# A change to a kernel

A Trainium2 kernel in raw Bass. Each change is traced through the code before it is run; then its result is given, and at the end why.

## The inputs

From the reference program:

~~~python
D_MODEL = 1024
BATCH = 1
SEQ = 1024
DEPTH = 2
DEC_BATCH = 8
DEC_SEQ = 8
PAST_LEN = 8192
PAGE_SIZE = 128
GLA_HEADS = 4
GLA_DK = 32
GLA_DV = 64
GLA_WIDTH = GLA_HEADS * GLA_DV
GLA_LOWRANK = 16
GLA_GATE_TAU = 16.0
GLA_CHUNK = 32
LRU_WIDTH = 256
LRU_BLOCKS = 4
LRU_BLOCK_W = LRU_WIDTH // LRU_BLOCKS
CONV_WIDTH = 4
LRU_C = 8.0
MLA_HEADS = 8
MLA_NOPE = 64
MLA_ROPE = 32
MLA_V = 64
MLA_WIDTH = MLA_HEADS * MLA_V
MLA_Q_LORA = 256
MLA_KV_LORA = 128
ROPE_THETA = 10000.0
ATTN_Q_BLOCK = 128
MIX_WIDTH = GLA_WIDTH + LRU_WIDTH + MLA_WIDTH
D_FF = -(-8 * D_MODEL // (3 * 256)) * 256
DEEPNORM_ALPHA = (2.0 * DEPTH) ** 0.25
DEEPNORM_BETA = (8.0 * DEPTH) ** -0.25
IN_SIZES = (GLA_HEADS * GLA_DK, GLA_HEADS * GLA_DK, GLA_WIDTH, GLA_WIDTH, GLA_LOWRANK,
            LRU_WIDTH, LRU_WIDTH, MLA_Q_LORA, MLA_KV_LORA, MLA_ROPE)
IN_COLS = sum(IN_SIZES)
kernel_name = 'hybrid_gla_rglru_mla_deepnorm_adaln_step'
~~~

The reference program's inputs, by name, type and shape:

~~~text
x_prompt: float32 [1, 1024, 1024]
x_sample: float32 [8, 8, 1024]
c_prompt: float32 [1, 1024]
c_sample: float32 [8, 1024]
state_gla: float32 [2, 8, 4, 32, 64]
state_lru: float32 [2, 8, 256]
state_conv: float32 [2, 8, 3, 256]
cache_ckv: float32 [2, 640, 128, 128]
cache_krope: float32 [2, 640, 128, 32]
page_table: int32 [8, 64]
ln_in_g: float32 [1024]
ln_in_b: float32 [1024]
w_ada: float32 [2, 1024, 6144]
b_ada: float32 [2, 6144]
w_in: float32 [2, 1024, 1712]
gla_w_gate: float32 [2, 16, 128]
gla_b_gate: float32 [2, 128]
gla_norm_g: float32 [2, 64]
lru_conv_w: float32 [2, 4, 256]
lru_conv_b: float32 [2, 256]
lru_w_a: float32 [2, 4, 64, 64]
lru_b_a: float32 [2, 256]
lru_w_x: float32 [2, 4, 64, 64]
lru_b_x: float32 [2, 256]
lru_lambda: float32 [2, 256]
mla_q_norm_g: float32 [2, 256]
mla_w_uq: float32 [2, 256, 8, 96]
mla_kv_norm_g: float32 [2, 128]
mla_w_uk: float32 [2, 128, 8, 64]
mla_w_uv: float32 [2, 128, 8, 64]
w_out: float32 [2, 1024, 1024]
ln1_g: float32 [2, 1024]
ln1_b: float32 [2, 1024]
ffn_w_gu: float32 [2, 1024, 5632]
ffn_w_down: float32 [2, 2816, 1024]
ln2_g: float32 [2, 1024]
ln2_b: float32 [2, 1024]
~~~

## The kernel

This version passes the check below. Parts that the changes do not touch are left out, as marked.

~~~python
from contextlib import ExitStack
import numpy as np
import concourse.bass as bass
from concourse import mybir
F32 = mybir.dt.float32
BF16 = mybir.dt.bfloat16
F32R = mybir.dt.float32r
I32 = mybir.dt.int32
ALU = mybir.AluOpType
ACT = mybir.ActivationFunctionType
AX = mybir.AxisListType
P = 128
D = 1024
KD = D // P
DEPTH = 2
assert DEPTH == 2
TP = 1024
SB, ST = 8, 8
TS = SB * ST
T = TP + TS
# ... lines 21 to 26 stand in the diff
TAU = 16.0
GC = 32
LRU_C = 8.0
H, NOPE, ROPE, VD = 8, 64, 32, 64
HALF = ROPE // 2
QL, L = 256, 128
ROPE_THETA = 10000.0
DFF = 2816
NF = DFF // P
ALPHA = (2.0 * DEPTH) ** 0.25
SCALE = (NOPE + ROPE) ** -0.5
NEG = -1e30
NPG = PAST // PAGE
KT_N = PAST // P
NCH = 4
CT = 768
CA = 512
CB = LOWRANK + QL + L + ROPE
B_DQ, B_KV, B_KR = LOWRANK, LOWRANK + QL, LOWRANK + QL + L
Q_ADA, Q_LN1G, Q_LN1B, Q_LN2G, Q_LN2B = 0, 48, 56, 64, 72
Q_CW, Q_CB, Q_BA, Q_BX, Q_LAM, Q_N = 80, 88, 90, 92, 94, 96
M_SH1, M_SC1, M_G1, M_SH2, M_SC2, M_G2 = 0, 8, 16, 24, 32, 40
C_ID, C_GP, C_LP, C_MP, C_GS, C_LS, C_MS, C_BD = 0, 128, 388, 516, 644, 780, 844, 908
C_CM, C_ONE, C_SM, C_RT, C_RC, C_CS, C_RM, C_SEL, C_II, C_N = 1164, 1292, 1420, 1932, 2220, 3308, 3820, 3828, 3837, 3901
def up(n):
    return -(-n // 32) * 32
def rows(blk):
    return P if blk < SMP else TS
def constants(n_phys):
    c = np.zeros((P, C_N), np.float32)
    c[:, C_ID:C_ID + P] = np.eye(P)
    i = np.arange(P)
    for n, ch, g, l, m in ((P, GC, C_GP, C_LP, C_MP), (TS, ST, C_GS, C_LS, C_MS)):
        t = i[:n]
        same = t[:, None] // ch == t[None, :] // ch
        tri = same & (t[:, None] <= t[None, :])
        ref = same & (t[:, None] % ch <= ch // 2 - 1)
        c[:n, g:g + n] = (tri * 1.0 - ref * 1.0) / TAU
        c[:n, g + n:g + 2 * n] = tri / TAU
        c[:n, g + 2 * n:g + 2 * n + n // ch] = (t[:, None] // ch == np.arange(n // ch)[None, :]) / TAU
        c[:n, l:l + n] = (same & (t[:, None] > t[None, :])) / TAU
        c[:n, m:m + n] = tri
    for h in range(H_GLA):
        c[DK * h:DK * h + DK, C_BD + DV * h:C_BD + DV * h + DV] = 1.0
    c[:, C_CM:C_CM + P] = np.where(i[:, None] < i[None, :], NEG, 0.0)
    c[:, C_ONE:C_ONE + P] = 1.0
    ks = np.arange(TS)
# ... lines 74 to 92 left out
def build(nc, a, out, n_phys):
    ctx = ExitStack()
    with ctx:
        base0 = -(-nc.sbuf_base // 64) * 64
        def at(name, off, shape, dt=F32):
            return nc.alloc_sbuf_tensor_at(name, shape, dt, offset=base0 + off)[:]
# ... lines 99 to 117 left out
        TMPF = at("ffn_sample_tmp", o, [P, 2, TS]); o += up(2 * TS * 4)
        KRT = at("kr_sampleT", o, [ROPE, TS]); o += up(TS * 4)
        o_small = o
# ... lines 121 to 129 left out
        TOKA = at("gv_gg", o, [P, NBLK, CA]); o += up(NBLK * CA * 4)
# ... lines 131 to 143 left out
        def sem(name):
            s = held[-1].enter_context(nc.semaphore(name))
            taken.append(s.num)
# ... lines 147 to 157 left out
        def run(stage, *args):
            with ExitStack() as own:
                held.append(own)
# ... lines 161 to 175 left out
        def group_norm(name, zr, g_col, b_col, sh, sc, added, beside=False, md=None):
# ... lines 177 to 197 left out
            def back(pe, g, c):
                t0, w = GROUPS[g]
# ... lines 200 to 237 left out
            def keep(eng, par, g, c):
                t0, w = GROUPS[g]
# ... lines 240 to 256 left out
                        back(pe, g, c)
            def on_act(act, g, step):
                if g == 0 and step == 4:
                    act.wait_ge(xd, 1)
                if step < 3:
                    root(act, 3 * g + step)
                if 1 <= step <= 3:
                    norm(act, 3 * g + step - 1)
                if step >= 4:
                    keep(act, 0, g, 2 * (step - 4))
            def on_dve(dve, lk, g, step):
                if step < 3:
                    stats(dve, lk, 3 * g + step)
                if 1 <= step <= 3:
                    scale(dve, lk, 3 * g + step - 1)
                if step >= 4:
                    keep(dve, 1, g, 2 * (step - 4) + 1)
            def params(dve):
                dve.tensor_scalar(PRM[:, g_col:g_col + 16], PRM[:, g_col:g_col + 16], ALPHA, None, ALU.mult).then_inc(xd, 1)
                dve.wait_ge(xd, 1)
            def samples(dve):
                hs = HT[:, :, TP:T].rearrange("p c (b t) -> p c b t", b=SB)
                xs = XT[:, :, TP:T].rearrange("p c (b t) -> p c b t", b=SB)
                dve.wait_ge(ea, 12)
                dve.wait_ge(ed, 12)
                dve.tensor_tensor(hs, xs, bc(ADA[:, sc:sc + KD, 1:9], ST), ALU.mult).then_inc(pm, 1)
                dve.wait_ge(pm, 1)
                ins = dve.tensor_tensor(hs, hs, bc(ADA[:, sh:sh + KD, 1:9], ST), ALU.add)
                if md is not None:
                    ins.then_inc(md[1], 1)
            def last_kept(eng):
                eng.wait_ge(ea, 12)
                eng.wait_ge(ed, 12)
            return on_pe, on_act, on_dve, params, samples, last_kept
        def modulate_prompt(eng, c, sh, sc):
            i, o = XT[:, c, 0:TP], HT[:, c, 0:TP]
            s, b = ADA[:, sc + c, 0:1], ADA[:, sh + c, 0:1]
            if eng is nc.scalar or c % 2 == 0:
                eng.activation(o, i, ACT.Identity, bias=b, scale=s)
            else:
                eng.tensor_scalar(o, i, s, b, ALU.mult, ALU.add)
        def modulate_samples(eng, done, sh, sc):
            for c in range(KD):
                hs = HT[:, c, TP:T].rearrange("p (b t) -> p b t", b=SB)
                xs = XT[:, c, TP:T].rearrange("p (b t) -> p b t", b=SB)
                eng.tensor_tensor(hs, xs, bc(ADA[:, sc + c, 1:9], ST), ALU.mult).then_inc(done, 1)
            eng.wait_ge(done, KD)
# ... lines 304 to 311 stand in the diff
            if wp < w:
                tmp = tmp[:, c % 2, :]
                lk(eng.tensor_tensor(tmp.rearrange("p (b t) -> p b t", b=SB),
                                     ps[:, wp:w].rearrange("p (b t) -> p b t", b=SB),
                                     bc(ADA[:, gate + c, 1:9], ST), ALU.mult))
                ins = eng.tensor_tensor(XT[:, c, TP:T], XT[:, c, TP:T], tmp, ALU.add)
            ins.then_inc(done, 1)
        def three_passes(pe, o, wh, wl, xh, xl, first, last):
            wh, wl, xh, xl = (v.bitcast(F32R) for v in (wh, wl, xh, xl))
            pe.matmul(o, wh, xh, start=first, stop=False)
            pe.matmul(o, wh, xl, start=False, stop=False)
            return pe.matmul(o, wl, xh, start=False, stop=last)
        def ada_vectors(eng, done, ps, n_m):
            eng.tensor_tensor(ADA[:, 0:n_m], ps[:, 0:n_m * 9].rearrange("p (m n) -> p m n", n=9),
                              bc(PRM[:, Q_ADA:Q_ADA + n_m], 9), ALU.add).then_inc(done, 1)
            eng.wait_ge(done, 1)
            for m in (M_SC1, M_SC2)[0:1 if n_m <= M_SC2 else 2]:
                eng.tensor_scalar(ADA[:, m:m + 8, :], ADA[:, m:m + 8, :], 1.0, 1.0 / ALPHA, ALU.add,
                                  ALU.mult).then_inc(done, 1)
        def of(name, at=None):
            v = a[name] if name in a else out[name]
            names = "abcdefg"[:len(v.shape) - 1]
            return v[bass.ds(layer[0] if at is None else at, 1)].rearrange(f"o {' '.join(names)} -> (o {names[0]}) {' '.join(names[1:])}")
        layer = [None]
        NA1 = 4
        o = r1 + up(NBLK * D * 4)
        WADA = at("w_ada_first", o, [P, NA1, 4, KD, P]); o += NA1 * 4 * KD * P * 4
        AV1 = at("ada_rows_first", o, [P, NA1, 512]); o += NA1 * 512 * 4
        assert o <= end
        def ada_quarter(pe, acc, src, k):
            j = k % 4
            return pe.matmul(acc[32 * j:32 * j + 9], CTT[:, k, :], src, start=(k < 4), stop=(k >= 4))
        WAN = at("w_ada_pair", o_ht + 4 * T * 4, [P, 2, 2, KD, P])
        AEV = at("ada_rows", (end - 1024) // 32 * 32, [P, 256])
        ADA_PAIRS, ADA_BLK = 24, 3
        def ada_row(m):
            return None if m < M_G1 else DEPTH - 1 - layer[0]
        def ada_load(eng, pairs, s_aw, s_aa):
            for q, p in enumerate(pairs):
                if q >= 2:
                    eng.wait_ge(s_aa, q - 1)
                eng.dma_start(WAN[:, q % 2], of("w_ada", ada_row(2 * p))[2 * p:2 * p + 2].rearrange(
                    "m p k n -> p m k n")).then_inc(s_aw[q % 2], 16)
        def ada_turn(pe, p):
            for m in (2 * p, 2 * p + 1):
                ins = pe.matmul(bank(7)[:, m * 9:m * 9 + 9], AEV[:, (m % 2) * P:(m % 2) * P + P],
                                CST[:, C_SEL:C_SEL + 9], start=True, stop=True)
# ... lines 359 to 384 left out
        o_thi = (o_small, o_in + 2 * KD * P * 4, o_in + 3 * KD * P * 4)
# ... lines 386 to 388 left out
        KRN = at("kr_turned", o_small + KD * P * 4, [P, NBLK, ROPE])
        assert o_small + KD * P * 4 + NBLK * ROPE * 4 <= r1
# ... lines 391 to 398 left out
        def stage_in():
# ... lines 400 to 402 left out
            s_ev = (sem("in_read_act"), sem("in_read_dve"))
            items = [("B", b, 0) for b in range(NBLK)] + [("A", b, 0) for b in range(NBLK)]
            GT0, NT = len(items), 6
            items += [("T", m, n) for m in range(NT) for n in range(3)]
# ... lines 407 to 412 left out
            with nc.Block() as block:
                @block.sync
                def _(sp):
# ... lines 416 to 418 left out
                    sp.dma_start(PRM[:, 0:Q_ADA + M_G1], of("params")[:, 0:Q_ADA + M_G1]).then_inc(s_p, 16)
                    sp.dma_start(PRM[:, Q_ADA + M_G1:Q_ADA + 48],
                                 of("params", ada_row(M_G1))[:, Q_ADA + M_G1:Q_ADA + 48]).then_inc(s_p, 16)
# ... lines 422 to 435 left out
                def _(pe):
                    def part(g, k):
                        kind, i, n = items[g]
                        first, last = k == 0, k == KD - 1
                        if kind == "T":
                            t0, w = GROUPS[n]
# ... lines 442 to 454 left out
                    for g in range(8, len(items)):
                        kind, i, n = items[g]
                        pe.wait_ge(s_ev[g % 2], (g - 8) // 2 + 1)
# ... lines 458 to 464 left out
                def read(eng, par, g):
# ... lines 466 to 471 left out
                    kind, i, n = items[g]
                    eng.wait_ge(s_mm, g + 1)
                    ps = bank(g % 8)
                    if kind == "A":
                        ins = put(TOKA[0:rows(i), i, :], ps[0:rows(i), 0:CA])
                    elif kind == "B":
                        ins = put(TOKB[0:rows(i), i, :], ps[0:rows(i), 0:CB])
                    else:
                        t0, w = GROUPS[n]
                        wp = min(t0 + w, TP) - t0
                        if i == 0:
                            ins = put(GQT[:, t0:t0 + w], ps[:, 0:w], DK ** -0.5)
                        elif i == 1:
                            ins = put(GKT[:, t0:t0 + w], ps[:, 0:w])
                        elif i >= 4:
                            eng.wait_ge(s_mn, 1)
                            ins = put(LG[:, i - 4, t0:t0 + w], ps[:, 0:w])
                        else:
                            ins = put(LXP[:, i - 2, 3 + t0:3 + t0 + wp], ps[:, 0:wp])
                            if wp < w:
                                ins = put(LXS[:, i - 2, :, 3:3 + ST],
                                          ps[:, wp:w].rearrange("p (b t) -> p b t", b=SB))
                    ins.then_inc(s_ev[par], 1)
                @block.scalar
                def _(act):
# ... lines 497 to 499 left out
                    def latent_squares(step):
                        if step == 0:
                            act.wait_ge(s_mz, 1)
                            act.wait_ge(s_ev[0], NBLK - NBLK // 2)
                            act.wait_ge(s_ev[1], NBLK // 2)
# ... lines 505 to 522 left out
                    for g in range(len(items)):
# ... lines 524 to 531 left out
                def _(dve):
# ... lines 533 to 536 left out
                    def kr_rope():
# ... lines 538 to 542 left out
                        dve.wait_ge(s_ev[0], NBLK - NBLK // 2)
                        dve.wait_ge(s_ev[1], NBLK // 2)
# ... lines 545 to 550 left out
                    def latent_norm(g):
# ... lines 552 to 563 left out
                        for blk in {27: range(0, 5), 29: range(5, NBLK)}.get(g, ()):
# ... lines 565 to 577 left out
                    for g in range(len(items)):
# ... lines 579 to 593 left out
        o = o_small
# ... lines 595 to 620 left out
        GN = at("gla_norm_g", o_small + 2880, [P, DV])
        assert o_small + 2880 + 256 <= r1
# ... lines 623 to 628 left out
        def stage_gla():
# ... lines 630 to 656 left out
            with nc.Block() as block:
# ... lines 658 to 677 left out
                def _(pool):
# ... lines 679 to 701 left out
                    gate = TOKA[:, :, 256:512].rearrange("p b (h v) -> p b h v", h=H_GLA)
                    for h in range(H_GLA):
                        ins = pool.tensor_tensor(gate[:, :, h, :], gate[:, :, h, :],
# ... lines 705 to 712 left out
                def _(pe):
# ... lines 714 to 792 left out
                    def lru_gates(c, w):
                        pe.wait_ge(s_xc, c + 1)
                        for i, (t0, n) in enumerate(GROUPS):
# ... lines 796 to 832 left out
                def turned(eng, copy, par, done):
                    for g in range(par, len(turns), 2):
# ... lines 835 to 837 left out
                        copy(HT[:, c, b0 * P:b0 * P + w], bank(g % 3)[:, 0:w]).then_inc(done, 1)
                @block.scalar
                def _(act):
# ... lines 841 to 852 left out
                    for g in range(len(GCHUNKS)):
                        v, ps = gate_tmp(g)
                        act.wait_ge(s_gp, g + 1)
                        ins = act.activation(v, ps, ACT.Abs)
# ... lines 857 to 899 left out
                    def sigmoids(c, w):
                        dst, b = ((LR[:, c], Q_BA), (LI[c], Q_BX))[w]
                        for i, (t0, n) in enumerate(GROUPS):
# ... lines 903 to 1119 left out
        HP = H // 2
# ... lines 1121 to 1137 left out
        RTMP = at("rope_tmp", o_small, [P, 384])
        NM = at("mla_neg_max", o_small + 1536, [P, 2])
        SUMS = at("mla_sums", o_small + 1568, [P, 4])
        def stage_mla_prompt():
# ... lines 1142 to 1157 left out
            QORD = (7, 0, 6, 1, 5, 2, 4, 3)
            def probs(i):
                return (PRS if i // 2 % 2 else PRL)[:, i % 2]
            items = [(hp, qb, f) for hp in range(HP) for qb in QORD for f in range(2)]
            NI, PER = len(items), 2 * SMP
# ... lines 1163 to 1167 left out
            for hp in range(1, HP):
                for j in range(NPJ):
                    pj_at.setdefault((hp - 1) * PER + 5 + j, []).append((hp, j))
# ... lines 1171 to 1175 left out
            def before(i):
                return max([x for x in range(i) if pbank(x) == pbank(i)], default=None)
            tb = []
            t_of = {}
            for i, (hp, qb, f) in enumerate(items):
                for j0 in range(0, qb + 1, 4):
                    t_of.setdefault(i, []).append(len(tb))
                    tb.append((i, j0, min(4, qb + 1 - j0)))
            def blocks(g):
                return range(4 * g, min(4 * g + 4, NBLK))
            with nc.Block() as block:
# ... lines 1187 to 1199 left out
                def _(pool):
# ... lines 1201 to 1207 left out
                    for n, i in enumerate(on_pool):
                        hp, j = order[i]
                        _, g, f = proj[j]
                        t0, w = GROUPS[g]
# ... lines 1212 to 1224 left out
                def _(pe):
# ... lines 1226 to 1246 left out
                    def project(i):
# ... lines 1248 to 1254 left out
                        ps = bank(pbank(i))
                        if kind == "q":
                            t0, w = GROUPS[n]
                            for k in range(2):
                                ins = pe.matmul(ps[:, 0:w], WUQ[:, k, 2 * hp + f, :], QNT[:, k, t0:t0 + w],
                                                start=(k == 0), stop=(k == 1))
                        elif kind == "k":
                            ins = pe.matmul(ps, (WUK0, WUK1)[hp // 2][:, (hp % 2) * P:(hp % 2) * P + P],
                                            CKT[:, n * 512:n * 512 + 512], start=True, stop=True)
                        else:
                            pe.wait_ge(s_pa, hp * NPJ + proj.index(("q", 2, f)) + 1)
                            ins = pe.matmul(ps[:, 0:TS], WUKT[:, 2 * hp + f, :], QT[0:NOPE, 2 * (hp % 2) + f, TP:T],
                                            start=True, stop=True)
                        ins.then_inc(s_pj, 1)
                    def scores(i):
                        hp, qb, f = items[i]
# ... lines 1271 to 1299 left out
                    def values(m):
                        hp, qb, _ = items[2 * m]
# ... lines 1302 to 1323 left out
                    for i in range(NI + 6):
                        if i < NI:
                            scores(i)
                        for blk in v_at.get(i, ()):
# ... lines 1328 to 1333 left out
                        for hp, j in pj_at.get(i, []):
# ... lines 1335 to 1344 left out
                def turned(eng, copy, g):
                    kind, i, c = turns[g]
                    eng.wait_ge(s_t, g + 1)
                    ps = bank(g % 8)
                    t0 = 4 * i * P
                    w = min(512, T - t0)
                    if kind == "w":
                        ins = copy(WUKT[:, 4 * i:4 * i + 4, :].rearrange("p h k -> p (h k)"), ps[0:NOPE, :])
                    elif kind == "k" and i == 2:
                        ins = copy(KRT, ps[0:ROPE, 0:w])
                    elif kind == "k":
                        ins = copy(KT[64:96, 0, t0:t0 + w], ps[0:ROPE, 0:w])
                    elif kind == "c":
                        ins = copy(CKT[:, t0:t0 + w], ps[:, 0:w])
                    else:
                        ins = copy(QNT[:, c, t0:t0 + w], ps[:, 0:w])
                    return ins
                def scores_item(i):
                    return (items[i][1] + 1) * P
                @block.scalar
                def _(act):
                    for g in t_act:
                        turned(act, act.copy, g).then_inc(s_ta, 1)
                    def read(i):
# ... lines 1369 to 1371 left out
                        ps = bank(pbank(i))
                        if hp >= 2 and j == 0:
                            act.wait_ge(s_sc, (hp - 1) * PER)
                        if kind == "q":
                            t0, w = GROUPS[n]
                            ins = act.copy(QT[0:NOPE, 2 * (hp % 2) + f, t0:t0 + w], ps[0:NOPE, 0:w])
                        elif kind == "k":
                            ins = act.copy(KT[0:NOPE, 2 * (hp % 2), n * 512:n * 512 + 512], ps[0:NOPE, :])
                        else:
                            ins = act.copy(QLAT[:, :, 2 * hp + f, :], ps[:, 0:TS].rearrange("p (b t) -> p b t", b=SB))
                        ins.then_inc(s_pa, 1)
                    def keep(m):
                        hp, qb, _ = items[2 * m]
# ... lines 1385 to 1397 left out
                    for i in range(NI):
# ... lines 1399 to 1408 left out
                        for blk in v_at.get(i, ()):
                            if blk % 2 == 0:
                                v_kept(blk)
                        for hp, j in pj_at.get(i, []):
# ... lines 1413 to 1417 left out
                def _(dve):
# ... lines 1419 to 1422 left out
                    def read(i):
# ... lines 1424 to 1428 left out
                        ps = bank(pbank(i))
                        if hp >= 2 and j == 0:
                            dve.wait_ge(s_sc, (hp - 1) * PER)
                        if kind == "k":
                            dve.tensor_copy(KT[0:NOPE, 2 * (hp % 2) + 1, n * 512:n * 512 + 512],
                                            ps[NOPE:P, :]).then_inc(s_pd, 1)
                            return
                        t0, w = GROUPS[n]
# ... lines 1437 to 1441 left out
                        dve.tensor_tensor(QT[64:96, s, t0:t0 + w], ps[64:96, 0:w],
                                          CST[64:96, C_RC + t0:C_RC + t0 + w], ALU.mult)
                        dve.tensor_tensor(RTMP[64:96, 0:w], ps[96:128, 0:w],
# ... lines 1445 to 1467 left out
                    for i in range(NI + 3):
# ... lines 1469 to 1474 left out
                        for blk in v_at.get(i, ()):
                            if blk % 2:
                                v_kept(blk)
                        for hp, j in pj_at.get(i, []):
# ... lines 1479 to 1495 left out
        o = o_small
# ... lines 1497 to 1508 left out
        def stage_mla_sample():
# ... lines 1510 to 1527 left out
            with nc.Block() as block:
# ... lines 1529 to 1642 left out
                def key_group(eng, copy, s, i, done):
# ... lines 1644 to 1649 left out
                    copy(dst, src).then_inc(done, 1)
                def probs_turned(eng, copy, s, y, done):
# ... lines 1652 to 1654 left out
                    copy(PDT[:, s % 2, y].rearrange("p i k -> p (i k)"), bank(5 + y)).then_inc(done, 1)
# ... lines 1656 to 1710 left out
                    for i in D_GROUPS:
                        key_group(dve, dve.tensor_copy, 0, i, s_kd)
                    for s in range(NS):
                        maximum(s)
                        if s + 1 < NS:
                            for i in D_GROUPS:
                                key_group(dve, dve.tensor_copy, s + 1, i, s_kd)
                        if s:
                            accumulate(s - 1)
                        probs_turned(dve, dve.tensor_copy, s, 0, s_pd)
                    accumulate(NS - 1)
                    dve.wait_ge(s_fp, 1)
                    lk(dve.tensor_copy(HMX[:, 0, :], bank(0)[0:SB, 0:P]))
                    lk(dve.tensor_tensor(HMX[:, 1, 0:64], HMX[:, 0, 0:64], HMX[:, 0, 64:P], ALU.min))
                    dve.tensor_tensor(HMX[:, 2].rearrange("p (f q) -> p f q", f=2),
                                      HMX[:, 1, 0:64].unsqueeze(1).to_broadcast([SB, 2, 64]),
                                      HMX[:, 0].rearrange("p (f q) -> p f q", f=2), ALU.subtract).then_inc(s_f, 1)
                    dve.wait_ge(s_fw, 1)
                    dve.tensor_tensor(FND[:, 1, :], LTD, FND[:, 0, :], ALU.mult).then_inc(s_f, 1)
                    dve.wait_ge(s_fp, 3)
                    lk(dve.reciprocal(FND[:, 1, :], bank(2)[:, 0:SB]))
                    lk(dve.tensor_tensor(FND[:, 0, :], FND[:, 0, :], FND[:, 1, :], ALU.mult))
                    dve.tensor_tensor(ACC, ACC, bc(FND[:, 0, :], L), ALU.mult).then_inc(s_f, 1)
                    dve.wait_ge(s_fo, 1)
                    dve.tensor_copy(OLT.rearrange("p b h t -> p (b h t)"), bank(5)).then_inc(s_fk, 1)
                    for h in range(H):
                        dve.wait_ge(s_w, h + 1)
                        r = 64 * (h % 2)
                        dve.tensor_copy(HT[r:r + 64, 4 + h // 2, TP:T], bank(h % 4)[r:r + 64, 0:TS]).then_inc(s_wc, 1)
        PARTS = [(0, 6), (6, 12), (12, 17), (17, NF)]
        NKU = 6
        NSW = 3
        o = r1
        MXH, MXL = at("mix_hi", o, [P, KD, T]), at("mix_lo", o_ht, [P, KD, T])
        HH, HL = at("h_hi", o, [P, KD, T]), at("h_lo", o_ht, [P, KD, T]); o += up(KD * T * 4)
        WOR, WOL = at("w_out", o, [P, KD, KD, P]), at("w_out_lo", o, [P, KD, KD, P])
        WRAW, WLO = at("w_ffn", o, [P, NSW, KD, P]), at("w_ffn_lo", o, [P, NSW, KD, P])
        o_woh = (end - KD * D * 4) // 64 * 64
        WOH = at("w_out_hi", o_woh, [P, KD, KD, P])
        o_whi = o_woh + (KD - NSW) * D * 4
        WHI = at("w_ffn_hi", o_whi, [P, NSW, KD, P])
        o_u = o + NSW * D * 4
        UT, UL = at("ffn_act", o_u, [P, NKU, T]), at("ffn_act_lo", o_u, [P, NKU, T]); o_u += NKU * T * 4
        UHR = at("ffn_act_hi", o_u, [P, NKU, T]); o_u += NKU * T * 4
        assert o_u <= o_whi
        o += KD * D * 4
        TMPR = at("sample_tmp", o, [P, 2, TS]); o += 2 * TS * 4
# ... lines 1758 to 1764 stand in the diff
        WDH = at("w_down_hi", r1 + 3 * D * 4 + 4 * NKL * P * 4, [P, 4, NKL, P])
        assert 3 * D * 4 + 8 * NKL * P * 4 <= KD * T * 4
        LAST_ORDER = (0, 5, 6, 1, 2, 7, 4, 3)
        LN1_LAST = {0: (0, 1), 1: (2,), 2: (3,), 3: (4, 5), 4: (6, 7)}
        def uh(k):
            return UHR[:, NKU - 1 - k]
        def stage_out_ffn():
            s_ow = [sem(f"w_out_{k}_in") for k in range(KD)]
            s_om, s_ev = sem("out_group_done"), sem("out_added")
            s_xh, s_xl, s_oh, s_ol = (sem(x) for x in ("mix_rounded", "mix_rest", "w_out_rounded", "w_out_rest"))
            s_md = (sem("h_modulated_act"), sem("h_modulated_dve"))
            s_w = [sem(f"w_ffn_{i}_in") for i in range(NSW)]
            s_w0, s_wt = sem("w_tail_0_in"), [sem(f"w_tail_{c}_in") for c in range(4, KD)]
            s_wh, s_wl, s_hh, s_hl = (sem(x) for x in ("w_ffn_rounded", "w_ffn_split", "h_rounded", "h_split"))
            s_mm, s_sl, s_um, s_uh, s_ul, s_dv = (sem(x) for x in (
                "ffn_group_in_psum", "silu_done", "u_product", "u_rounded", "u_split", "down_added"))
            og = [(c, n) for n in range(2) for c in range(KD)] + [(c, 2) for c in LAST_ORDER]
            pieces = []
            for f0, f1 in PARTS:
                for f in range(f0, f1):
                    pieces += [("g", f, f0, KD, (0, 1, 2)), ("u", f, f0, KD, (0, 1, 2))]
                if f1 < NF:
                    pieces += [("d", c, f0, f1 - f0, (0, 1, 2)) for c in range(KD)]
            IL = len(pieces)
            f0 = PARTS[-1][0]
            pieces += [("d", c, f0, NKL, (n,)) for n in range(3) for c in range(KD)]
            NPC, NLD = len(pieces), IL + KD
# ... lines 1792 to 1797 stand in the diff
                return bank(g % 8 if g < KD else g % 4)
            def out_added(eng, n):
                eng.wait_ge(s_ev, KD * (n + 1))
            def weights(i):
                if i < IL or IL < i < IL + 4:
                    slot, nk = (i if i < IL else i - 1) % NSW, pieces[i][3]
                    return WRAW[:, slot, 0:nk], WLO[:, slot, 0:nk], WHI[:, slot, 0:nk]
                if i == IL:
                    return [v[:, 0:NKL * P].rearrange("p (k n) -> p k n", n=P)
                            for v in (UT[:, NKU - 1], UL[:, NKU - 1], uh(NKU - 1))]
                return [v[:, i - IL - 4] for v in (WDR, WDL, WDH)]
            def arrival(i):
                if i < IL or IL < i < IL + 4:
                    r_ = i if i < IL else i - 1
                    return s_w[r_ % NSW], 16 * (r_ // NSW + 1)
                return (s_w0, 16) if i == IL else (s_wt[i - IL - 4], 16)
            def added(eng, n):
                eng.wait_ge(s_dv, (len(PARTS) - 1) * 3 * KD + (n + 1) * KD)
            ln1_pe, ln1_act, ln1_dve, ln1_params, ln1_samples, ln1_kept = group_norm(
                "ln1", ZG, Q_LN1G, Q_LN1B, M_SH2, M_SC2, out_added, beside=True, md=s_md)
            ln_pe, ln_act, ln_dve, ln_params, ln_samples, _ = group_norm(
                "ln2", ZF, Q_LN2G, Q_LN2B, M_SH1, M_SC1, added)
            home_of = [g % 4 if g < NE or g >= GL + KD else (g - NE + 4) % 8 for g in range(len(gg))]
            home = [bank(b) for b in home_of]
            reader = {"g": s_sl, "u": s_um, "d": s_dv}
            seen, number = {"g": 0, "u": 0, "d": 0}, []
            silu_of = {}
            updated, due = {}, []
            for i, n in gg:
                kind, c = pieces[i][0:2]
                seen[kind] += 1
# ... lines 1829 to 1835 stand in the diff
            for g in range(len(gg)):
                free.append(number[held_by[home_of[g]]] if home_of[g] in held_by else None)
                held_by[home_of[g]] = g
            with nc.Block() as block:
                @block.sync
                def _(sp):
                    for k in range(KD):
                        sp.dma_start(WOR[:, :, k, :], of("w_out")[:, k].rearrange("p (c n) -> p c n", n=P)
                                     ).then_inc(s_ow[k], 16)
                    for i, (kind, c, f0, nk, _) in enumerate(pieces[:NLD]):
                        if i < NSW:
                            sp.wait_ge(s_om, 2 * KD + 2 * i + 2)
                        elif i >= IL + 4:
                            sp.wait_ge(s_mm, ends[IL - 1])
                        elif i > IL:
                            sp.wait_ge(s_mm, ends[min(i - 1 - NSW, IL - 1)])
                        else:
                            sp.wait_ge(s_mm, ends[min(i, IL - 1) - NSW])
                        if kind == "d":
                            src = a["w_down"][bass.ds(layer[0], 1), c, :, f0:f0 + nk]
                        else:
                            src = a["w_gu"][bass.ds(layer[0], 1), 2 * c + (kind == "u")]
                        sp.dma_start(weights(i)[0], src.rearrange("o p k n -> (o p) k n")).then_inc(arrival(i)[0], 16)
                @block.tensor
                def _(pe):
                    def part(g, k):
                        c, n = og[g]
                        t0, w = GROUPS[n]
                        return three_passes(pe, out_home(g)[:, 0:w], WOH[:, c, k, :], WOL[:, c, k, :],
                                            MXH[:, k, t0:t0 + w], MXL[:, k, t0:t0 + w], k == 0, k == KD - 1)
                    for k in range(KD):
                        pe.wait_ge(s_xl, k + 1)
                        pe.wait_ge(s_ol, k + 1)
                        for g in range(8):
                            ins = part(g, k)
                            if k == KD - 1:
                                ins.then_inc(s_om, 1)
                    for g in range(KD, len(og)):
                        n, at_ = divmod(g, KD)
                        pe.wait_ge(s_ev, g - KD + 1 if g < KD + 4 else g - 3)
                        for k in range(KD):
                            ins = part(g, k)
                        ins.then_inc(s_om, 1)
                        for step in LN_BESIDE[n][at_]:
# ... lines 1880 to 1886 stand in the diff
                            pe.wait_ge(*free[g])
                        elif g < 4:
                            pe.wait_ge(s_ev, 2 * KD + 4 + g + 1)
                        else:
                            ln1_kept(pe)
                        if n == 0:
                            pe.wait_ge(s_wl, i + 1)
                        for k in range(nk):
# ... lines 1895 to 1901 stand in the diff
                        ins.then_inc(s_mm, 1)
                        for step in LN1_LAST.get(g, ()):
                            ln1_pe(pe, 2, step)
                        for step in LN_BESIDE[n][c] if i >= NLD else ():
                            ln_pe(pe, n - 1, step)
                    for step in range(8):
                        ln_pe(pe, 2, step)
                def order(split, group, ln1, h_parts, ln):
                    for g, (i, n) in enumerate(gg):
                        group(g, i, n)
                        for step in LN1_LAST.get(g, ()):
                            ln1(2, step)
                        if g == max(LN1_LAST):
                            h_parts(2)
                        if NE < g < NE + NSW:
                            split(g - NE + 2)
                        if n == 0 and i >= NSW and i + 2 < NLD:
                            split(i + 2)
                        for step in LN_BESIDE[n][pieces[i][1]] if i >= NLD else ():
                            ln(n - 1, step)
                    for step in range(8):
                        ln(2, step)
                @block.scalar
                def _(act):
                    def split(i):
                        raw, _, wh = weights(i)
                        act.wait_ge(*arrival(i))
                        act.copy(wh.bitcast(F32R), raw).then_inc(s_wh, 1)
                    def h_rounded(n):
                        t0, w = GROUPS[n]
                        act.wait_ge(s_md[0], 4 * (n + 1))
                        act.wait_ge(s_md[1], 4 * (n + 1) + (n == 2))
                        for k in range(KD):
# ... lines 1935 to 1941 stand in the diff
                                act.wait_ge(s_um, 3 * (f - 1) + n + 1)
                            act.activation(SGT[:, n, 0:w], home[g][:, 0:w], ACT.Silu).then_inc(s_sl, 1)
                        elif kind == "u":
                            act.wait_ge(s_um, 3 * f + n + 1)
                            act.copy(uh(f - f0)[:, t0:t0 + w].bitcast(F32R),
                                     UT[:, f - f0, t0:t0 + w]).then_inc(s_uh, 1)
                    for k in range(KD):
                        act.copy(MXH[:, k].bitcast(F32R), HT[:, k]).then_inc(s_xh, 1)
                        act.wait_ge(s_ow[k], 16)
                        act.copy(WOH[:, :, k, :].bitcast(F32R), WOR[:, :, k, :]).then_inc(s_oh, 1)
                    for g in range(KD, len(og)):
                        n, at_ = divmod(g, KD)
                        if g == 2 * KD:
                            h_rounded(0)
                        for step in LN_BESIDE[n][at_]:
                            ln1_act(act, n - 1, step)
                        if n == 2 and at_ in (3, 5, 7):
                            split((at_ - 3) // 2)
                    h_rounded(1)
                    order(split, group, lambda n, step: ln1_act(act, n, step), h_rounded,
                          lambda n, step: ln_act(act, n, step))
                @block.vector
                def _(dve):
                    lk, lk2 = chain(dve, "out_dve"), chain(dve, "ffn_dve")
                    ln1_params(dve)
                    ln_params(dve)
                    def split(i):
                        raw, wl, wh = weights(i)
                        dve.wait_ge(s_wh, i + 1)
                        dve.tensor_tensor(wl.bitcast(F32R), raw, wh, ALU.subtract).then_inc(s_wl, 1)
                    def h_rest(n):
                        t0, w = GROUPS[n]
                        if n == 2:
                            ln1_samples(dve)
                        for k in range(KD):
# ... lines 1977 to 2005 stand in the diff
                        dve.wait_ge(s_oh, k + 1)
                        dve.tensor_tensor(WOL[:, :, k, :].bitcast(F32R), WOR[:, :, k, :], WOH[:, :, k, :],
                                          ALU.subtract).then_inc(s_ol, 1)
# ... lines 2009 to 2015 stand in the diff
                            ln1_dve(dve, lk, n - 1, step)
                        if n == 2 and at_ in (3, 5, 7):
                            split((at_ - 3) // 2)
                    h_rest(1)
                    order(split, group, lambda n, step: ln1_dve(dve, lk, n, step), h_rest,
                          lambda n, step: ln_dve(dve, lk2, n, step))
                    ln_samples(dve)
        CROW = at("c_rows", o_ht, [9, D])
        SROW = at("silu_rows", o_ht + D * 4, [9, D])
        def stage_start():
            s_cr, s_id, s_ln, s_sel, s_pt, s_ap, s_rest = (sem(x) for x in (
                "c_rows_in", "identity_in", "ln_in_params_in", "selectors_in", "page_rows_in", "ada_params_in", "consts_in"))
            s_x = [sem(f"x_{blk}_in") for blk in range(NBLK)]
            s_w = [sem(f"w_ada_{j}_in") for j in range(NA1)]
            s_eps, s_cv, s_cp, s_ct, s_z = (sem(x) for x in (
                "eps_ready", "c_silu", "c_in_psum", "c_turned", "ada_banks_zero"))
            s_acc, s_row, s_done, s_add = (sem(x) for x in (
                "ada_rows_in_psum", "ada_rows_kept", "ada_turned", "ada_ready"))
            st, sq, rs, nm = (sem("ln_in" + x) for x in ("_mean_var", "_std", "_rstd", "_row_done"))
            tb, ea, ed, xd, pm = (sem("ln_in" + x) for x in (
                "_back_in_psum", "_back_act", "_back_dve", "_params", "_modulated"))
            gg = [(c, n) for c in range(KD) for n in range(3)]
            STAGES = [(0, 8), (8, 16), (16, 24)]
            def back_bank(g):
                return bank(5 + g % 3)
            def keep(eng, g, f):
                c, n = gg[g]
                t0, w = GROUPS[n]
                eng.wait_ge(tb, g + 1)
                f(XT[:, c, t0:t0 + w], back_bank(g)[:, 0:w], PRM[:, Q_LN1G + c:Q_LN1G + c + 1],
                  PRM[:, Q_LN1B + c:Q_LN1B + c + 1]).then_inc((ea, ed)[g % 2], 1)
            with nc.Block() as block:
                @block.sync
                def _(sp):
                    sp.dma_start(CROW, a["c_rows"]).then_inc(s_cr, 16)
                    sp.dma_start(CST[:, 0:P], a["consts"][:, 0:P]).then_inc(s_id, 16)
                    sp.dma_start(PRM[:, Q_LN1G:Q_LN1G + 16], a["ln_in"]).then_inc(s_ln, 16)
                    for blk in range(NBLK):
                        src = a["x_prompt"][blk * P:blk * P + P, :] if blk < SMP else a["x_sample"]
                        sp.dma_start(Z[0:rows(blk), blk, :], src).then_inc(s_x[blk], 16)
                    sp.dma_start(CST[:, C_SEL:C_N], a["consts"][:, C_SEL:C_N]).then_inc(s_sel, 16)
                    for j in range(NA1):
                        sp.dma_start(WADA[:, j], a["w_ada"][DEPTH - 1, 4 * j:4 * j + 4].rearrange(
                            "m p k n -> p m k n")).then_inc(s_w[j], 16)
                    sp.dma_start(PRM[:, Q_ADA:Q_ADA + 48], a["params"][DEPTH - 1, :, Q_ADA:Q_ADA + 48]).then_inc(s_ap, 16)
                    sp.dma_start(IBASE, a["idx_base"]).then_inc(s_pt, 16)
# ... lines 2062 to 2097 left out
                def _(pe):
# ... lines 2099 to 2110 left out
                    def back(g):
                        c, n = gg[g]
                        t0, w = GROUPS[n]
# ... lines 2114 to 2221 left out
def kernel(**inputs):
    import concourse.bacc as bacc
    from concourse.bass_utils import run_bass_kernel_spmd
    x = {k: np.asarray(v) for k, v in inputs.items()}
# ... lines 2226 to 2286 left out
    for k, v in arrays.items():
# ... lines 2288 to 2290 left out
    for k, shape in outs.items():
# ... lines 2292 to 2306 left out
~~~

## The check

Each version is built for the chip and then run in the instruction-level simulator with its race detector on. The run must end, and the outputs must be finite and agree with the reference within bounds. A version can fail by a data race, a semaphore race, a deadlock, NaN or inf, wrong values, a read of memory that it has not written, or a refusal by the build. The simulator fills memory that was never written with NaN and refuses most reads of bytes that still belong to an earlier tile.

## Change 1, to the kernel above

~~~diff
--- before.py
+++ after.py
@@ -21,6 +21,7 @@
 NBLK = 9
 SMP = NBLK - 1
 GROUPS = [(0, 384), (384, 384), (768, 320)]
+WIDE = [(0, 256), (256, 416), (672, 416)]
 PAST, PAGE = 8192, 128
 H_GLA, DK, DV = 4, 32, 64
 LOWRANK = 16
@@ -304,8 +305,8 @@
             for c in range(KD):
                 hs = HT[:, c, TP:T].rearrange("p (b t) -> p b t", b=SB)
                 eng.tensor_tensor(hs, hs, bc(ADA[:, sh + c, 1:9], ST), ALU.add).then_inc(done, 1)
-        def residual(eng, lk, done, tmp, ps, c, n, gate):
-            t0, w = GROUPS[n]
+        def residual(eng, lk, done, tmp, ps, c, span, gate):
+            t0, w = span
             wp = min(t0 + w, TP) - t0
             ins = eng.scalar_tensor_tensor(XT[:, c, t0:t0 + wp], ps[:, 0:wp], ADA[:, gate + c, 0:1],
                                            XT[:, c, t0:t0 + wp], ALU.mult, ALU.add)
@@ -1758,7 +1759,7 @@
         o_zg = o_woh - 3 * D * 4
         ZG = at("ln1_rows", o_zg, [P, 3, D])
         assert o <= o_zg and o_u - 3 * T * 4 >= o_woh and o_u - 2 * NKU * T * 4 + 5 * T * 4 <= o_zg
-        SGT = at("silu_tmp", o_small, [P, 3, 384])
+        SGT = at("silu_tmp", o_small, [P, 3, 416])
         ZF = at("ln2_rows", r1, [P, 3, D])
         NKL = NF - PARTS[-1][0]
         WDR, WDL = (at("w_down" + x, r1 + 3 * D * 4, [P, 4, NKL, P]) for x in ("", "_lo"))
@@ -1792,6 +1793,9 @@
             gg = [(i, n) for i in range(NSW) for n in range(2)] + [(i, 2) for i in range(NSW)]
             NE = 2 * NSW
             gg += [(i, n) for i in range(NSW, NPC) for n in pieces[i][4]]
+            OLD = 4
+            def span(i, n):
+                return WIDE[n] if OLD <= i < IL else GROUPS[n]
             ends = [max(g for g, u in enumerate(gg) if u[0] == i) + 1 for i in range(NPC)]
             GL = ends[IL - 1]
             def out_home(g):
@@ -1829,7 +1833,7 @@
                 number.append((reader[kind], seen[kind]))
                 if kind == "g":
                     silu_of[c, n] = seen[kind]
-                due.append(updated.get((c, n), 0) if kind == "d" else 0)
+                due.append(max((v for (x, _), v in updated.items() if x == c), default=0) if kind == "d" else 0)
                 if kind == "d":
                     updated[c, n] = seen[kind]
             held_by, free = {}, []
@@ -1880,7 +1884,7 @@
                             ln1_pe(pe, n - 1, step)
                     for g, (i, n) in enumerate(gg):
                         kind, c, f0, nk, ns = pieces[i]
-                        t0, w = GROUPS[n]
+                        t0, w = span(i, n)
                         wi = i if i < NLD else IL + c
                         _, wl, wh = weights(wi)
                         if free[g] is not None:
@@ -1895,7 +1899,7 @@
                             if i == 0:
                                 pe.wait_ge(s_hl, KD * n + k + 1)
                             if kind == "d" and c == 0:
-                                pe.wait_ge(s_ul, 3 * (f0 + k) + n + 1)
+                                pe.wait_ge(s_ul, 3 * (f0 + k) + (n if i < IL else min(n + 1, 2)) + 1)
                             xh, xl = (uh(k), UL[:, k]) if kind == "d" else (HH[:, k], HL[:, k])
                             ins = three_passes(pe, home[g][:, 0:w], wh[:, k], wl[:, k],
                                                xh[:, t0:t0 + w], xl[:, t0:t0 + w], k == 0, k == nk - 1)
@@ -1935,7 +1939,7 @@
                             act.copy(HH[:, k, t0:t0 + w].bitcast(F32R), HT[:, k, t0:t0 + w]).then_inc(s_hh, 1)
                     def group(g, i, n):
                         kind, f, f0 = pieces[i][0:3]
-                        t0, w = GROUPS[n]
+                        t0, w = span(i, n)
                         if kind == "g":
                             act.wait_ge(s_mm, g + 1)
                             if f:
@@ -1977,29 +1981,29 @@
                             dve.wait_ge(s_hh, KD * n + k + 1)
                             dve.tensor_tensor(HL[:, k, t0:t0 + w].bitcast(F32R), HT[:, k, t0:t0 + w],
                                               HH[:, k, t0:t0 + w], ALU.subtract).then_inc(s_hl, 1)
-                    def rest(f, f0, n):
-                        t0, w = GROUPS[n]
+                    def rest(f, f0, i, n):
+                        t0, w = span(i, n)
                         u = UT[:, f - f0, t0:t0 + w]
                         dve.wait_ge(s_uh, 3 * f + n + 1)
                         dve.tensor_tensor(UL[:, f - f0, t0:t0 + w].bitcast(F32R), u, uh(f - f0)[:, t0:t0 + w],
                                           ALU.subtract).then_inc(s_ul, 1)
                     def group(g, i, n):
                         kind, c, f0 = pieces[i][0:3]
-                        t0, w = GROUPS[n]
+                        t0, w = span(i, n)
                         if kind == "u":
                             dve.wait_ge(s_mm, g + 1)
                             dve.wait_ge(s_sl, silu_of[c, n])
                             dve.tensor_tensor(UT[:, c - f0, t0:t0 + w], SGT[:, n, 0:w], home[g][:, 0:w],
                                               ALU.mult).then_inc(s_um, 1)
                             if n:
-                                rest(c, f0, n - 1)
+                                rest(c, f0, i, n - 1)
                             if n == 2:
-                                rest(c, f0, 2)
+                                rest(c, f0, i, 2)
                         elif kind == "d":
                             dve.wait_ge(s_mm, g + 1)
                             if due[g]:
                                 dve.wait_ge(s_dv, due[g])
-                            residual(dve, lk2, s_dv, TMPF, home[g], c, n, M_G2)
+                            residual(dve, lk2, s_dv, TMPF, home[g], c, span(i, n), M_G2)
                     for k in range(KD):
                         dve.wait_ge(s_xh, k + 1)
                         dve.tensor_tensor(MXL[:, k].bitcast(F32R), HT[:, k], MXH[:, k], ALU.subtract).then_inc(s_xl, 1)
@@ -2009,7 +2013,7 @@
                     for g, (c, n) in enumerate(og):
                         at_ = g % KD
                         dve.wait_ge(s_om, g + 1)
-                        residual(dve, lk, s_ev, TMPR, out_home(g), c, n, M_G1)
+                        residual(dve, lk, s_ev, TMPR, out_home(g), c, GROUPS[n], M_G1)
                         if g == 2 * KD:
                             h_rest(0)
                         for step in LN_BESIDE[n][at_] if n else ():
~~~

### Trace

1. The hunks, in order.
- A module constant `WIDE = [(0, 256), (256, 416), (672, 416)]` is added beside `GROUPS`.
- `residual` takes a `(t0, w)` pair in place of `n`. It touches XT, ADA, the tmp tile and one PSUM bank.
- SGT grows from `[P, 3, 384]` to `[P, 3, 416]` at `o_small`.
- `OLD = 4` and `span(i, n)` are added: WIDE for 4 <= i < IL, else GROUPS.
- `due` becomes the maximum over all n of the same c (semaphore s_dv).
- PE takes `span(i, n)`. Its s_ul wait uses `min(n + 1, 2)` for i >= IL.
- ACT takes `span(i, n)` for SGT, UT and uh.
- DVE `rest` takes i. Its `group` uses span for UT, UL, SGT and the residual call.
- The out-projection residual passes `GROUPS[n]`.

2. Coverage and shapes. GROUPS covers 0–384, 384–768, 768–1088. WIDE covers 0–256, 256–672, 672–1088. Both tile T = 1088 exactly. The widest fp32 output is 416 * 4 = 1664 bytes, inside the 2 KiB bank that the Trainium skill's PSUM page gives as the limit for one matmul. 416 moving columns is below 512. Each group still has one home bank, and the `gg` order is unchanged, so `home_of`, `ends`, s_mm counts and `free` keep their values.

3. Names and scopes. `residual` has a parameter called `span`, while `span` the function lives in `stage_out_ffn`. They are different scopes, and the call `span(i, n)` in the DVE group sees the function. IL is set before `span` is called. The two printed callers of `residual` both pass pairs, and both printed callers of `rest` pass four arguments. The generator in `due` uses its own `x` and the loop's c.

4. Does SGT spill? It is 3 * 416 * 4 = 4992 bytes from `o_small`, up from 4608. The assertion `o_small + KD * P * 4 + NBLK * ROPE * 4 <= r1` gives 4096 + 1152 = 5248 bytes below r1. So SGT ends at least 256 bytes before r1, where HH and ZF start. TMPF lies before `o_small`. The norm's own small tiles are in lines left out, so nothing is claimed about them.

5. Do a g piece and its u piece agree on a span? Pieces 0..3 are g0, u0, g1, u1, all GROUPS; f = 2 is pieces 4 and 5, both WIDE. The boundary falls between features. For f = 2, n = 1, ACT writes SGT[:, 1, 0:416] and DVE reads `SGT[:, n, 0:w]` with w = 416. The slot's reuse is held by `act.wait_ge(s_um, 3 * (f - 1) + n + 1)`: for f = 2, n = 1 that is 5, the u product f = 1, n = 1. Slots are per n, so the wider write does not reach a neighbouring slot.

6. UT, uh and UL. For f = 2, n = 1 DVE writes UT[:, 2, 256:672] and increments s_um to 8. ACT waits `3 * f + n + 1` = 8 and copies the same columns to uh. `rest(c, f0, i, 1)` waits s_uh 8 and overwrites the same columns with UL. At n = 2 the calls are rest 1, then rest 2. For i = 1 the order is n = 0, 1 and later 2, all GROUPS as before. Every column of each feature is therefore written within one span set.

7. Part 0 down pieces mix the sets: k = 0, 1 were written in GROUPS, k = 2..5 in WIDE, and reads are WIDE. Can a read outrun the split? For n = 0, columns 0–256 lie in GROUPS 0, and the wait is 3k + 1. For n = 1, columns 256–672 lie in GROUPS 0 and 1, and the wait 3k + 2 covers both. For n = 2 it waits 3k + 3, everything. Features k = 2..5 match span for span. Only c = 0 waits; c = 1..7 follow in PE order after c = 0 has waited for n = 2. This holds.

8. Last part: f = 17..21 are written in WIDE and read in GROUPS, since i >= IL. For n = 0, columns 0–384 need WIDE 0 and 1; `min(1, 2) + 1` = 2, so for f = 21 it waits 65. For n = 1, columns 384–768 need WIDE 1 and 2; the wait is 66, all of them. n = 2 waits 66. Can PE starve? s_ul reaches 66 at the u group (f = 21, n = 2), which precedes all these in `gg`. DVE's rest 2 there waits s_uh 66, which ACT gives after s_um 66. No later PE group is needed, so there is no cycle.

9. HH and HL read across group borders for i >= 4. Columns 256–672 need h groups 0 and 1. PE waited `s_hl` up to KD * 2 + 8 = 24 at group (0, 2), which stands before (3, 0) in `gg`. All of HL is therefore ready by then.

10. UT overwritten by the next part: could the wider span cut into a down matmul still reading? DVE's u product waits `s_mm, g + 1`. The Trainium skill's TensorE page says that matmuls start and complete in program order, so all down groups of the former part are done. The uh write follows s_um, and is ordered behind the same point.

11. XT across parts. In part 0, does residual (c, 1), on 256–672, meet ln1's ACT writes in GROUPS? PE runs `ln1_kept` at g = 6, the first use of bank 4, with ea and ed at 12. The residual waits on s_mm of a much later group, so it is ordered after them.

12. `due`. In part 0, (0, 0) has due 0, (0, 1) has due 1, (0, 2) has due 2. The latter two wait on the DVE's own preceding residual: extra, but it has been issued and will complete, and due is always below the group's own number. In part 1, (0, 0) waits s_dv 3. In the last part, (0, 0) covers 0–384, touched by WIDE 0 and 1 of part 2, and waits for the number of (0, 2) there, 48 + 3 = 51. (0, 1) covers 384–768, touched by WIDE 1 and 2, and waits for the newer number 73. s_dv is incremented only by DVE and in this order, so a value names a unique prefix.

13. The sample columns. For WIDE n = 2, wp = 1024 − 672 = 352 < 416, and ps[:, 352:416] is 64 columns = 8 * 8. For n = 0 and 1, wp = w, so there is no sample branch. TMPF[c % 2] is rewritten two c later, after lk waits and due waits in between. For i >= IL, wp = 256 of 320, as before.

14. ln2. It works in GROUPS, and `added` waits 72 + 8(n + 1). The earlier WIDE updates are the first 72. While ln2 writes group n − 1 into XT, the last residuals write GROUPS n, which are disjoint columns. This works because the last part stays on GROUPS.

15. Weighing. The riskiest new accesses are the last down pieces reading UL across WIDE borders, closed by `min(n + 1, 2)`, and the residual across part borders, closed by the maximum in `due`. SGT's growth is bounded by the KRN assertion. No fault was found in the printed lines; what remains is the left-out placement near `o_small`. The forecast is a pass.

Verdict before the run: it passes the check (chance of passing: 90 in 100).

### Result

The version passed the check. It also gave the right result on a Trainium2 chip.

## Why change 1 passed

A near version failed with a data race:

~~~text
RaceCondition: Single-core race (core 0)
READ(ffn_act_hi_184) without proper synchronization with prior op WRITE(ffn_act_hi_184) which is Activation instruction #950, but this READ is only synchronized with Activation instructions through #949.
Prior Instruction I-16533 : ACT TensorCopy wait:S[u_product]>=65 out=[dt.float32r@ffn_act_hi_184_set+1344:[[6528, 128], [1, 416]]] in=[dt.float32@ffn_act_182_set+4608:[[6528, 128], [1, 416]]]  update:S[u_rounded]++1
[cut]
~~~

From that version to this one:

~~~diff
--- before.py
+++ after.py
@@ -1900,5 +1900,5 @@
                                 pe.wait_ge(s_hl, KD * n + k + 1)
                             if kind == "d" and c == 0:
-                                pe.wait_ge(s_ul, 3 * (f0 + k) + n + 1)
+                                pe.wait_ge(s_ul, 3 * (f0 + k) + (n if i < IL else min(n + 1, 2)) + 1)
                             xh, xl = (uh(k), UL[:, k]) if kind == "d" else (HH[:, k], HL[:, k])
                             ins = three_passes(pe, home[g][:, 0:w], wh[:, k], wl[:, k],
~~~

The likeliest break is the border between the two column sets. Features 17..21 are produced in `WIDE` spans, but the last down pieces (i >= IL) read in `GROUPS`. For n = 0 PE reads columns 0–384; `WIDE` 0 ends at 256, so columns 256–384 come from `WIDE` 1.

The near version waited only `3 * (f0 + k) + n + 1`, which for f = 21, n = 0 is 64. The message's write is the ACT copy waiting `S[u_product]>=65`: 3 * 21 + 1 + 1, so f = 21, n = 1. Its output offset 1344 = 1088 + 256 is `uh(4)` from column 256, 416 wide. The reader is cut from the message; it is likely the n = 0 matmul on `uh(4)`, covered only through ACT #949.

The passing line asks for `min(n + 1, 2)`, so 65. `rest` reaches 65 only after `dve.wait_ge(s_uh, 3 * f + n + 1)`, itself 65, so the ACT copy and the DVE subtract are both ordered before PE reads. n = 1 waits 66, all of f = 21. The rule comes from the code and the message: wait for the last producer span that overlaps the columns read.

The trace in hindsight. The forecast was right. Step 8 decided it: the counts 65 and 66 recompute, and the near version's message names the very write that 65 covers. Step 12's due values (1, 2, 3, 51, 73) and step 4's 4992 against 5248 bytes also recount. Step 4 leaves the norm's small tiles open because their lines are left out; the pass in the simulator and the right result on the chip show no damage from SGT's growth in those runs.

To carry over. When a change gives a producer other column spans than its consumer, recompute each wait as the count of the last producer span that overlaps the columns read, at both places where the span sets meet.
